# A change to a kernel

A Trainium2 kernel in raw Bass. Each change is traced through the code before it is run; then its result is given, and at the end why.

## The inputs

From the reference program:

~~~python
D_MODEL = 1024
BATCH = 1
SEQ = 512
DEPTH = 1
GRID_W = 64
MEM_LEN = 256
HEAD_DIM = 64
NA_HEADS = 8
NA_WIDTH = NA_HEADS * HEAD_DIM
CONV_WIDTH = D_MODEL - NA_WIDTH
MIX_WIDTH = NA_WIDTH + CONV_WIDTH
CONV_K = 3
NA_WIN_ROWS = 8
NA_WIN_COLS = 16
MEM_HEADS = 4
MEM_HEAD_DIM = 128
MEM_WIDTH = MEM_HEADS * MEM_HEAD_DIM
N_EXPERTS = 16
EC_CAPACITY_FACTOR = 2
EXPERT_FF = 2048
LN_EPS = 1e-5
DN_ALPHA = (2 * DEPTH) ** 0.25
DN_BETA = (8 * DEPTH) ** -0.25
kernel_name = "hybrid_na2d_shortconv_memxattn_ecmoe"
_drawn_inputs = setup_inputs
def setup_inputs(seed: int = 0) -> dict:
    key = jax.random.key(seed)
    ks = jax.random.split(key, 20)
    nrm = lambda k, shape, scale: jax.random.normal(k, shape, jnp.float32) * scale
    L = DEPTH
    return {
        "x": nrm(ks[0], (BATCH, SEQ, D_MODEL), 1.0),
        "mem": nrm(ks[1], (BATCH, MEM_LEN, D_MODEL), 1.0),
        "w_in": nrm(ks[2], (L, D_MODEL, 3 * NA_WIDTH + 3 * CONV_WIDTH), D_MODEL ** -0.5),
        "na_rpb": nrm(ks[3], (L, NA_HEADS, 2 * NA_WIN_ROWS - 1, 2 * NA_WIN_COLS - 1), 0.1),
        "conv_w": nrm(ks[4], (L, CONV_K, CONV_WIDTH), CONV_K ** -0.5),
        "w_mix_out": nrm(ks[5], (L, MIX_WIDTH, D_MODEL), MIX_WIDTH ** -0.5 * DN_BETA),
        "ln1_g": 1.0 + nrm(ks[6], (L, D_MODEL), 0.02),
        "ln1_b": nrm(ks[7], (L, D_MODEL), 0.02),
        "w_mem_q": nrm(ks[8], (L, D_MODEL, MEM_WIDTH), D_MODEL ** -0.5),
        "w_mem_k": nrm(ks[9], (L, D_MODEL, MEM_WIDTH), D_MODEL ** -0.5),
        "w_mem_v": nrm(ks[10], (L, D_MODEL, MEM_WIDTH), D_MODEL ** -0.5),
        "w_mem_out": nrm(ks[11], (L, MEM_WIDTH, D_MODEL), MEM_WIDTH ** -0.5 * DN_BETA),
        "ln2_g": 1.0 + nrm(ks[12], (L, D_MODEL), 0.02),
        "ln2_b": nrm(ks[13], (L, D_MODEL), 0.02),
        "w_router": nrm(ks[14], (L, D_MODEL, N_EXPERTS), D_MODEL ** -0.5),
        "w_exp_gate": nrm(ks[15], (L, N_EXPERTS, D_MODEL, EXPERT_FF), D_MODEL ** -0.5),
        "w_exp_up": nrm(ks[16], (L, N_EXPERTS, D_MODEL, EXPERT_FF), D_MODEL ** -0.5),
        "w_exp_down": nrm(ks[17], (L, N_EXPERTS, EXPERT_FF, D_MODEL), EXPERT_FF ** -0.5 * DN_BETA),
        "ln3_g": 1.0 + nrm(ks[18], (L, D_MODEL), 0.02),
        "ln3_b": nrm(ks[19], (L, D_MODEL), 0.02),
    }
def setup_inputs(seed=0):
    import zlib
    import numpy as np
    out = dict(_drawn_inputs(seed))
    spreads = {}
    factors = {'na_rpb': 8.0,
     'ln1_b': 2.804,
     'ln3_g': 24.741,
     'ln3_b': 24.153,
     'ln2_g': 2.678,
     'ln2_b': 3.719}
    for name, (base, spread) in spreads.items():
        noise = np.random.default_rng([zlib.crc32(name.encode()), seed]).standard_normal(out[name].shape)
        drawn = base * np.exp(spread * noise) if base else spread * noise
        out[name] = __import__('jax').numpy.asarray(drawn.astype(out[name].dtype))
    for name, factor in factors.items():
        out[name] = (out[name] * factor).astype(out[name].dtype)
    return out
~~~

## The kernel

This version passes the check below. Parts that the changes do not touch are left out, as marked.

~~~python
from contextlib import ExitStack
import concourse.bass as bass
import numpy as np
from concourse import mybir
F32 = mybir.dt.float32
F32R = mybir.dt.float32r
ALU = mybir.AluOpType
ACT = mybir.ActivationFunctionType
AX = mybir.AxisListType.X
P = 128
D, S, M = 1024, 512, 256
KT, TT, MT = D // P, S // P, M // P
GRID_W, ROWS = 64, S // 64
# ... lines 14 to 16 left out
E, CAP, FF = 16, 64, 2048
PAIRS = E // 2
ALPHA = float(2 ** 0.25)
EPS = 1e-5
FMIN = float(np.finfo(np.float32).min)
SLOT = 4096
# ... lines 23 to 32 left out
    return "xT" if j in IN_XT else FIRST_SLOT[j]
USED_FIRST = {j: max(m for m in range(j) if m not in (EARLY, SCATTERED) and place(m) == place(j))
              for j in range(FIRST_LOTS, CPP)}
def landings(j):
# ... lines 37 to 43 stand in the diff
C_SWAP = C_BELOW + 128
C_SEL = C_SWAP + 2 * E
C_ALL = C_SEL + 4 * E
def shape_constants():
    c = np.zeros((P, C_ALL), np.float32)
    i = np.arange(P)
    row, at = i % ROWS, i % ROWS * GRID_W + i // ROWS
    c[:, C_ID:C_ID + P] = i[:, None] == i[None, :]
    c[:, C_TRI:C_TRI + P] = at[:, None] <= at[None, :]
    c[:, C_UPTO:C_UPTO + P] = row[:, None] <= row[None, :]
    c[:, C_BELOW:C_BELOW + P] = row[:, None] < row[None, :]
    c[:, C_SWAP:C_SWAP + 2 * E] = i[:, None] == (np.arange(2 * E)[None, :] + E) % (2 * E)
# ... lines 56 to 63 stand in the diff
KIND = (0, 1, 1, 2)
PJ_MK, PJ_MV, PJ_C, PJ_H, PJ_B, PJ_OUT, PJ_MQ = 8, 12, 14, 18, 22, 26, 34
PJ_X1_LOGITS, PJ_ROUTER_T, PJ_ROUTER, PJ_MO = 42, 43, 44, 45
TN_NA, TN_X1, TN_MP, TN_AFF, TN_MASK = 0, 16, 24, 32, 33
# ... lines 68 to 72 left out
EP = 32
PIECES = 32
PIECE_CHUNK = [c for c in range(8) for _ in range(4)]
V_PIECES, MK_PIECES, MV_PIECES, CONV_PIECES = range(8, 12), range(12, 16), range(16, 20), range(20, 32)
PIECE_PJ = list(range(8)) + [None for _ in V_PIECES] + list(range(PJ_MK, PJ_MV)) + [None for _ in MV_PIECES] \
    + list(range(PJ_C, PJ_OUT))
# ... lines 79 to 90 left out
def build(nc, x, x_turned, mem_turned, dense, na_bias, conv_w, ln1_g, ln1_b,
          ln2_g, ln2_b, router, experts, ln3_g, ln3_b, consts, out):
    with ExitStack() as ctx:
        def sb(name, *shape):
            return ctx.enter_context(nc.sbuf_tensor(name, [P, *shape], F32))
        def sem(name):
            return ctx.enter_context(nc.semaphore(name))
        ring = sb("ring", SLOTS * SLOT)
        res = sb("res", TT, D)
        xT = sb("xT", KT, S)
        yt = sb("yt", SLOT)
        work = sb("work", 6 * 512)
        kv = sb("kv", 2048)
        ln = sb("ln", 2, D)
        cst = sb("cst", C_N)
# ... lines 106 to 109 left out
        def parts(name, tensor, at, *shape):
            return nc.alloc_sbuf_tensor_at(name, [P, *shape], F32R, offset=nc.lookup_mloc(tensor).addr + 4 * at)
# ... lines 112 to 140 left out
        ident = cst[:, C_ID:C_ID + P]
        y_acc = xT[:, :, :].rearrange("p k t -> p (k t)").rearrange("p (t d) -> p t d", t=TT)
        xeT = yt[:, 0:1024].rearrange("p (k n) -> p k n", k=KT)
        hidT = yt[:, 1024:1536].rearrange("p (s n) -> p s n", s=4)
        ye = yt[:, 1536:2560]
        scat = yt[:, 2560:3072].rearrange("p (t n) -> p t n", t=TT)
        pick = yt[:, 3072:3584].rearrange("p (t e n) -> p t e n", t=TT, e=2)
        pick_g = yt[:, 3584:4096].rearrange("p (t e n) -> p t e n", t=TT, e=2)
        last_hidT = [hidT, work[:, 0:512].rearrange("p (s n) -> p s n", s=4)]
        last_y = ye[:, 0:512]
        last_rows, last_g, last_b = work[:, 2048:2560], work[:, 2560:3072], kv[:, 512:1024]
        half_sum = kv[:, 1024:1152]
        of_token = cst[:, C_HALF_ROW:C_HALF_ROW + 2 * TT].rearrange("p (t n) -> p t n", t=TT)
        ln3_rows = [work[0:1, 2048:3072], kv[0:1, 1024:2048]]
        silu = [work[:, 512 * b:512 * b + 512] for b in range(2)]
        hid = [work[:, 1024 + 512 * b:1536 + 512 * b] for b in range(2)]
# ... lines 157 to 179 stand in the diff
        nmax = [stat[:, 2 * b:2 * b + 2] for b in range(2)]
        ssum = [stat[:, 4 + 2 * b:6 + 2 * b] for b in range(2)]
        rsum = [stat[:, 8 + 2 * b:10 + 2 * b] for b in range(2)]
        bn = stat[:, 12:24].rearrange("p (a n) -> p a n", a=2)
        var_eps = stat[:, 26:27]
        def rstd(t):
            return stat[:, 44 + t:45 + t]
# ... lines 187 to 194 left out
        pj, ps, pt, pv = bank[0:2], bank[2:4], bank[4:6], bank[6:8]
# ... lines 196 to 203 left out
        ln_in = sem("ln_in")
# ... lines 205 to 217 left out
        gate_kept, gathered, xe_kept = sem("gate_kept"), sem("gathered"), sem("xe_kept")
# ... lines 219 to 221 left out
        turned = sem("turned")
        turn_kept = [sem(f"turn_kept{b}") for b in range(2)]
# ... lines 224 to 229 left out
        var_ready, gained, rstd_ready, normed = (sem(n) for n in ("var_ready", "gained", "rstd_ready", "normed"))
        vec = sem("vec")
        logits_done, lmaxed, lexped, aff_ready, chosen_ready, ranked = (
            sem(n) for n in ("logits_done", "lmaxed", "lexped", "aff_ready", "chosen_ready", "ranked"))
# ... lines 234 to 243 stand in the diff
        scat_turned, scat_kept, last_ye, last_mixed, last_kept = (
            sem(n) for n in ("scat_turned", "scat_kept", "last_ye", "last_mixed", "last_kept"))
        slots_found, slots_kept, ln_spread, ln_halved, rows_laid = (
# ... lines 247 to 314 left out
        def _(sp):
# ... lines 316 to 320 left out
            def load_rooms(j, rooms, landed):
                for row, cols, room in rooms:
                    sp.dma_start(room, exp_src(0, j)[:, row, cols]).then_inc(landed, 16)
# ... lines 324 to 356 left out
            for c, done in ((6, 15), (7, 19), (CH_OUT, 23), (CH_OUT + 1, 27)):
                sp.wait_ge(lo_split, done)
                load_pre(c)
            sp.wait_ge(maxed, NU - 1)
            sp.dma_start(res[:], x.rearrange("(t p) d -> p t d", p=P)).then_inc(res_in, 16)
# ... lines 362 to 377 left out
            sp.dma_start(late, consts[:, C_N:C_ALL]).then_inc(late_in, 16)
# ... lines 379 to 386 left out
            sp.wait_ge(turned, TN_MASK + 1)
            sp.wait_ge(above_ready, 1)
            load_rooms(EARLY, early_in_choice, early_in)
            sp.wait_ge(normed, 2 * TT)
# ... lines 391 to 400 left out
            for row, to in zip((ln3_g, ln3_b), ln3_rows):
                sp.dma_start(to, row).then_inc(ln_in, 16)
# ... lines 403 to 415 left out
            for t in range(TT):
                sp.wait_ge(normed, 2 * TT + t + 1)
# ... lines 418 to 421 left out
        def _(pool):
            nc.gpsimd.memset(neg_half, -0.5).then_inc(half_set, 1)
            for a in range(2):
                k = slice(4 * a, 4 * a + 4)
                pool.wait_ge(first_hi, a + 1)
                nc.gpsimd.tensor_tensor(piece[:, 0, 1, k, :], raw_piece(0)[:, k, :], piece[:, 0, 0, k, :].bitcast(F32),
                                        ALU.subtract).then_inc(first_lo, 1)
            def out_low(g):
# ... lines 430 to 433 left out
                nc.gpsimd.tensor_tensor(lo, raw, hi.bitcast(F32), ALU.subtract).then_inc(out_lo_pool, 1)
            for p in range(1, PIECES):
                pool.wait_ge(hi_split, p)
                nc.gpsimd.tensor_tensor(piece[:, p % 2, 1, :, :], raw_piece(p), piece[:, p % 2, 0, :, :].bitcast(F32),
                                        ALU.subtract).then_inc(lo_split, 1)
# ... lines 439 to 441 left out
            def inverse_std(n):
                pool.wait_ge(var_ready, n + 1)
                nc.gpsimd.tensor_tensor(rstd(n % TT), var_eps, neg_half, ALU.pow).then_inc(rstd_ready, 1)
            for g in POOL_GROUPS[len(POOL_EARLY):]:
                out_low(g)
            for n in range(2 * TT):
                inverse_std(n)
                for g in range(2 * n, min(2 * n + 2, MQ_GROUPS)):
                    k = slice(2 * g, 2 * g + 2)
                    pool.wait_ge(mq_hi_split, g + 1)
                    nc.gpsimd.tensor_tensor(mq_w[1][:, k, :], pre_chunk(CH_MQ)[:, k, :], mq_w[0][:, k, :].bitcast(F32),
                                            ALU.subtract).then_inc(mq_lo_split, 1)
                if n == TT - 1:
                    for h in range(MO_GROUPS):
# ... lines 456 to 461 stand in the diff
                                        ALU.mult).then_inc(y_started, 1)
            pool.wait_ge(ln_in, 32 * 3)
            for a in range(2):
                nc.gpsimd.partition_broadcast(ln[:, a, :], ln3_rows[a]).then_inc(ln_spread, 1)
# ... lines 466 to 482 left out
        def _(act):
            def load_ln(g, b):
                act.dma_start(ln[:, 0, :], g.to_broadcast([P, D])).then_inc(ln_in, 16)
                act.dma_start(ln[:, 1, :], b.to_broadcast([P, D])).then_inc(ln_in, 16)
# ... lines 487 to 491 left out
            def split(p):
# ... lines 493 to 498 left out
                nc.scalar.activation(piece[:, p % 2, 0, :, :], raw_piece(p), ACT.Copy).then_inc(hi_split, 1)
            def keep_turn(n, dst):
                act.wait_ge(turned, n + 1)
                nc.scalar.activation(dst, pt[n % 2][:, :].rearrange("p (a b) -> p a b", a=4), ACT.Copy)\
                    .then_inc(turn_kept[n % 2], 1)
            def keep_proj(n, dst, width=512):
                act.wait_ge(projected, n + 1)
                nc.scalar.activation(dst, pj[n % 2][:, 0:width], ACT.Copy).then_inc(proj_kept[n % 2], 1)
            def split_x(k):
                act.wait_ge(x_in[k // 2], 16)
                nc.scalar.activation(x_hi[:, k, :], x_raw[:, k, :], ACT.Copy).then_inc(x_hi_kept, 1)
            def split_first(a):
                k = slice(4 * a, 4 * a + 4)
                act.wait_ge(first_in, 16)
                nc.scalar.activation(piece[:, 0, 0, k, :], raw_piece(0)[:, k, :], ACT.Copy).then_inc(first_hi, 1)
# ... lines 514 to 521 left out
            nc.scalar.activation(edge_x[0].rearrange("p k (s t) -> p k s t", s=2), edge_tokens(x_raw), ACT.Copy)                .then_inc(edge_hi_kept, 1)
# ... lines 523 to 535 left out
            for a in range(2):
                k = slice(4 * a, 4 * a + 4)
                nc.scalar.activation(m_hi[:, k, :], memT[:, k, :], ACT.Copy).then_inc(mem_hi_split, 1)
# ... lines 539 to 541 left out
            for a in range(2):
                nc.scalar.activation(vp[:, a, :], px[a][:, :], ACT.Copy).then_inc(v_kept_act, 1)
            def keep_att(hp):
                act.wait_ge(pv_done, 4 * hp + 4)
                nc.scalar.activation(y_hi[:, hp, :], pv[hp % 2][:, :], ACT.Copy).then_inc(att_hi, 1)
            def split_out(g):
                raw, hi, _ = out_group(g)
                nc.scalar.activation(hi, raw, ACT.Copy).then_inc(out_hi, 1)
            for u in range(NU):
                act.wait_ge(maxed, u + 1)
                if u >= 2:
                    act.wait_ge(turned, TN_NA + u - 1)
# ... lines 554 to 566 left out
                for n in FILL[u]:
# ... lines 568 to 574 left out
                    elif n >= PJ_B:
                        act.wait_ge(conv_gated, n - PJ_B + 1)
                        nc.scalar.activation(y_hi[:, 4 + n - PJ_B, :], pj[n % 2][:, :], ACT.Copy).then_inc(conv_hi, 1)
# ... lines 578 to 601 left out
            for g in range(MQ_GROUPS):
                k = slice(2 * g, 2 * g + 2)
                nc.scalar.activation(mq_w[0][:, k, :], pre_chunk(CH_MQ)[:, k, :], ACT.Copy).then_inc(mq_hi_split, 1)
            def keep_x1(t):
                for a in range(2):
                    n = TN_X1 + 2 * t + a
                    act.wait_ge(turned, n + 1)
                    nc.scalar.activation(x_hi[:, 4 * a:4 * a + 4, P * t:P * t + P],
                                         pt[n % 2][:, :].rearrange("p (a b) -> p a b", a=4), ACT.Copy).then_inc(x1_hi, 1)
            def mem_exp(v):
                b = v % 2
                act.wait_ge(maxed, NU + v + 1)
                act.wait_ge(turned, TN_MP + v - 1 if v >= 2 else TN_NA + NU)
# ... lines 615 to 632 left out
            for h in range(MH):
                keep_proj(PJ_MQ + 4 + h, cq[:, h, 256:512], 256)
                nc.scalar.activation(mo_w[0][:, h, :], pre_chunk(CH_MO)[:, h, :], ACT.Copy).then_inc(mo_hi_split, 1)
            keep_proj(PJ_X1_LOGITS, x1_logits)
            keep_proj(PJ_ROUTER_T, router_t)
            act.wait_ge(normed, TT)
            load_ln(ln2_g, ln2_b)
            for v in range(MU):
                if v >= 2:
                    act.wait_ge(pv_done, NU + v - 1)
                keep_turn(TN_MP + v, prT[v % 2])
                if v + 2 < MU:
                    mem_exp(v + 2)
# ... lines 646 to 653 stand in the diff
                act.wait_ge(exp_used, i * CPP + (CPE * e + 4 * g + 3))
                nc.scalar.activation(silu[g], bank[2 * g][:, :], ACT.Silu).then_inc(silu_done, 1)
            def keep_hidden(i, e, g, to):
                act.wait_ge(hid_turned, i * 4 + (2 * e + g + 1))
                nc.scalar.activation(to, bank[4][:, :].rearrange("p (s n) -> p s n", s=4), ACT.Copy).then_inc(hidT_kept, 1)
            def experts(i, last=False):
                for e in range(1 if last else 2):
# ... lines 661 to 665 left out
                    if last:
                        nc.scalar.activation(last_y, bank[5][:, :], ACT.Copy).then_inc(last_ye, 1)
                        act.wait_ge(ln_spread, 2)
                        for a, to in enumerate((last_g, last_b)):
                            for n in range(2):
                                h = slice(64 * n, 64 * n + 64)
                                nc.scalar.activation(to[h, :], ln[h, a, 512 * n:512 * n + 512], ACT.Copy).then_inc(ln_halved, 1)
                        continue
                    for n in range(2):
                        nc.scalar.activation(ye[64 * e:64 * e + 64, 512 * n:512 * n + 512],
                                             bank[5][64 * n:64 * n + 64, :], ACT.Copy).then_inc(ye_kept, 1)
# ... lines 677 to 683 left out
        def _(pe):
            def turn(n, blocks):
                if n >= 2:
                    pe.wait_ge(turn_kept[n % 2], n // 2)
                for a, (src, rows, cols) in enumerate(blocks):
                    mm = nc.tensor.transpose(pt[n % 2][0:cols, a * P:a * P + rows], src, ident[0:rows, 0:rows])
                mm.then_inc(turned, 1)
# ... lines 691 to 704 left out
            def keep_clock(n):
                for _ in range(n):
                    nc.tensor.matmul(pv[0][:, 0:128], ident, cst[:, 0:128], start=True, stop=True)
            def turns_kept(n):
                for b in range(2):
                    pe.wait_ge(turn_kept[b], n // 2 + 1)
            def v_from_x(p):
                hi, lo = (piece[:, p % 2, h].rearrange("p k n -> p (k n)").rearrange("p (k n) -> p k n", k=2)
                          for h in range(2))
                k0 = 2 * (p - V_PIECES[0])
# ... lines 715 to 772 left out
            def mem_v(p):
                hi, lo = (piece[:, p % 2, h].rearrange("p k n -> p (k n)").rearrange("p (k n) -> p k n", k=2)
                          for h in range(2))
                k0 = 2 * (p - MV_PIECES[0])
# ... lines 777 to 796 left out
            def na_scores(u):
# ... lines 798 to 803 left out
                for j in range(2):
                    h = slice(64 * j, 64 * j + 64)
                    at = M * (u % 2)
# ... lines 807 to 868 left out
            def turn_res(first, t, done):
                pe.wait_ge(normed, done)
# ... lines 871 to 910 left out
            def mem_pv(v):
                t, hp = divmod(v, 2)
                n = TN_MP + v
                pe.wait_ge(turn_kept[n % 2], n // 2 + 1)
# ... lines 915 to 942 left out
            def router_through_x1():
                n = PJ_X1_LOGITS
                pe.wait_ge(proj_kept[n % 2], n // 2)
                pe.wait_ge(router_scaled, 1)
# ... lines 947 to 951 left out
                router_products(n, lambda k: pre_chunk(CH_MO_T)[:, k, :], True, True).then_inc(projected, 1)
            def router_turned():
                n = PJ_ROUTER
# ... lines 955 to 961 stand in the diff
            turn_res(TN_X1, 3, 4)
            mem_scores(0)
            mem_scores(1)
# ... lines 965 to 981 left out
            for part, o in enumerate((o_hi, o_lo)):
                for h in range(MH):
                    mm = nc.tensor.matmul(ps[1][EP * h:EP * h + EP, :], wo_router[:, h, :], o[:, h, :].bitcast(F32),
# ... lines 985 to 996 stand in the diff
            pe.wait_ge(aff_ready, 1)
            turn(TN_AFF, [(aff[:, 2 * b:2 * b + 2, :].rearrange("p t e -> p (t e)"), P, 2 * E) for b in range(2)])
# ... lines 999 to 1029 stand in the diff
                elif first and j == EARLY:
                    pe.wait_ge(early_in, 16 * len(early))
                elif first and j == SCATTERED:
                    pe.wait_ge(scattered_in, 16 * len(scattered))
                elif first and j in IN_XT:
                    pe.wait_ge(xT_in, 16 * (IN_XT.index(j) + 2))
                elif first:
# ... lines 1037 to 1041 left out
            def turn_scat():
                pe.wait_ge(picked, PAIRS + 1)
# ... lines 1044 to 1095 left out
            def scatter_before(i, cs):
                for c in cs:
# ... lines 1098 to 1100 left out
                    else:
                        pe.wait_ge(mix_kept, i * MIX + (c - MIX))
                    mm = nc.tensor.matmul(pv[(c + 1) % 2][:, :], scat[:, t, :], ye[:, 512 * n:512 * n + 512],
                                          start=True, stop=True)
# ... lines 1105 to 1114 stand in the diff
                        if not first:
                            pe.wait_ge(mix_kept, i * MIX)
                        for t in range(TT):
                            mm = nc.tensor.transpose(pv[0][:, P * t:P * t + P], pick_g[:, t].rearrange("p e n -> p (e n)"),
                                                     ident)
                        mm.then_inc(mixed, 1)
                    for g in range(2):
                        if not first or e:
                            pe.wait_ge(hid_ready, i * 4 + (2 * e + g - 1))
# ... lines 1124 to 1134 stand in the diff
                                pe.wait_ge(xe_kept, i * 2 + 2)
# ... lines 1136 to 1141 stand in the diff
                                                          exp_rhs(j, first, k, c), start=kk == 0, stop=kk == KT - 1)
                                if first and k == 1 and j in [USED_FIRST[m] for m in IN_HALVES]:
                                    mm.then_inc(half_used, 1)
# ... lines 1145 to 1167 left out
                    for g in range(2):
# ... lines 1169 to 1172 left out
                        if e and g == 0:
                            pe.wait_ge(half_picked, i + 2)
# ... lines 1175 to 1195 left out
        def _(dve):
            links = [0]
            def link(ins):
                links[0] += 1
                ins.then_inc(vec, 1)
                dve.wait_ge(vec, links[0])
            def keep_turn(n, dst):
                dve.wait_ge(turned, n + 1)
                nc.vector.tensor_copy(dst, pt[n % 2][:, :].rearrange("p (a b) -> p a b", a=4))\
                    .then_inc(turn_kept[n % 2], 1)
            nc.vector.memset(kv[:, 0:512], 1.0).then_inc(ones_set, 1)
# ... lines 1207 to 1211 left out
            nc.vector.tensor_tensor(edge_x[1].rearrange("p k (s t) -> p k s t", s=2), edge_tokens(x_raw),
                                    edge_x[0].rearrange("p k (s t) -> p k s t", s=2).bitcast(F32), ALU.subtract)                .then_inc(edge_lo_kept, 1)
# ... lines 1214 to 1220 left out
            def taps(m, second):
                y, u = taps_out[:, m, :], uT[:, m, :]
                def add(to, of, tap):
# ... lines 1224 to 1286 left out
            def variance(t, nth):
                link(nc.vector.bn_aggr(mv_of(t), bn.rearrange("p a n -> p (a n)")))
                if nth:
                    dve.wait_ge(rstd_ready, nth)
                nc.vector.tensor_scalar(var_eps, mv_of(t)[:, 1:2], EPS, None, ALU.add).then_inc(var_ready, 1)
            def gain(buf, t, nth):
                dve.wait_ge(ln_in, 32 * (nth // TT + 1))
                row = buf[:, t, :]
                nc.vector.scalar_tensor_tensor(row, row, mv_of(t)[:, 0:1], ln[:, 0, :], ALU.subtract, ALU.mult)\
                    .then_inc(gained, 1)
            def shift(buf, t, nth):
                dve.wait_ge(gained, nth + 1)
                dve.wait_ge(rstd_ready, nth + 1)
                row = buf[:, t, :]
                nc.vector.scalar_tensor_tensor(row, row, rstd(t), ln[:, 1, :], ALU.mult, ALU.add).then_inc(normed, 1)
# ... lines 1302 to 1307 left out
            def scale_router():
# ... lines 1309 to 1313 left out
                last.then_inc(router_scaled, 1)
# ... lines 1315 to 1322 left out
            def x1_low(t):
                for a in range(2):
                    n = TN_X1 + 2 * t + a
                    dve.wait_ge(x1_hi, 2 * t + a + 1)
                    nc.vector.tensor_tensor(y_lo[:, 4 * a:4 * a + 4, P * t:P * t + P],
                                            pt[n % 2][:, :].rearrange("p (a b) -> p a b", a=4),
                                            x_hi[:, 4 * a:4 * a + 4, P * t:P * t + P].bitcast(F32), ALU.subtract)\
                        .then_inc(turn_kept[n % 2], 1)
# ... lines 1331 to 1340 left out
            def mem_max(v):
# ... lines 1342 to 1345 left out
                nc.vector.tensor_scalar(nmax[b], nmax[b], float(P) ** -0.5, None, ALU.mult).then_inc(maxed, 1)
            mem_max(0)
            mem_max(1)
            def mem_low(v):
                t, hp = divmod(v, 2)
                at = (slice(None), slice(2 * hp, 2 * hp + 2), slice(P * t, P * t + P))
                dve.wait_ge(mem_hi, v + 1)
                nc.vector.tensor_tensor(o_lo[at], pv[v % 2][:, 0:256].rearrange("p (j n) -> p j n", j=2),
                                        o_hi[at].bitcast(F32), ALU.subtract).then_inc(att_kept[v % 2], 1)
            normalise(NU)
            for v in range(MU):
# ... lines 1357 to 1375 left out
                if v == 5:
                    norm(res, t, TT + t)
            variance(1, TT + 1)
            gain(res, 1, TT + 1)
            mem_low(MU - 1)
            add_half(PJ_MO, 2, 0)
            shift(res, 1, TT + 1)
            add_half(PJ_MO, 2, 1)
            variance(2, TT + 2)
            gain(res, 2, TT + 2)
# ... lines 1386 to 1403 stand in the diff
            link(nc.vector.tensor_reduce(lmax, aff, AX, ALU.max))
            nc.vector.tensor_tensor(aff, aff, per_tile(lmax), ALU.subtract).then_inc(lmaxed, 1)
            dve.wait_ge(lexped, 1)
            link(nc.vector.tensor_reduce(lsum, aff, AX, ALU.add))
# ... lines 1408 to 1420 stand in the diff
                if r == rounds - 1:
                    nc.vector.max(top8, values).then_inc(lists_ready, 1)
                    break
# ... lines 1424 to 1448 stand in the diff
            ranks = bass.AP(ranks.tensor, ranks.offset, [list(ranks.ap[0]), [0, 2 * TT], [1, CAP]])
            one = pick.rearrange("p t e n -> p (t e) n")
            one_g = pick_g.rearrange("p t e n -> p (t e) n")
            def picks(i):
                def by_slot(a):
                    v = a[:, bass.ds(i, 1)]
                    return bass.AP(v.tensor, v.offset, [list(v.ap[0]), [1, 2 * TT], [0, CAP]])
                nc.vector.tensor_tensor(one, ranks, by_slot(rank), ALU.is_equal).then_inc(half_picked, 1)
                dve.wait_ge(half_picked, i + 1)
                nc.vector.tensor_tensor(one_g, one, by_slot(gate), ALU.mult).then_inc(picked, 1)
            def norm_sums(t):
                for a in range(2):
                    link(nc.vector.bn_stats(bn[:, a, :], y_acc[:, t, 512 * a:512 * a + 512]))
                norm(y_acc, t, 2 * TT + t)
            def keep_gathered(i):
                for a in range(2):
                    dve.wait_ge(gathered, i * 2 + (a + 1))
                    nc.vector.tensor_copy(xeT[:, 4 * a:4 * a + 4, :], pv[a][:, :].rearrange("p (k n) -> p k n", k=4))\
                        .then_inc(xe_kept, 1)
            def experts(i, last=False):
                def gated_twice():
                    v, w = pick[:, :, 0:1, :], gate[:, LAST, :, 0:1]
                    nc.vector.tensor_tensor(
                        pick_g, bass.AP(v.tensor, v.offset, [list(v.ap[0]), [2 * CAP, TT], [0, 2], [1, CAP]]),
                        bass.AP(w.tensor, w.offset, [list(w.ap[0]), [2, TT], [0, 2], [0, CAP]]), ALU.mult).then_inc(picked, 1)
                def keep_scat():
                    dve.wait_ge(scat_turned, 1)
                    nc.vector.tensor_copy(scat, pv[0][:, :].rearrange("p (t n) -> p t n", t=TT)).then_inc(scat_kept, 1)
                def keep_slots():
                    dve.wait_ge(slots_found, 1)
                    nc.vector.tensor_tensor(half_row[:, :], pv[1][:, 0:1], cst[:, C_HALF:C_HALF + 1], ALU.add)
                    nc.vector.tensor_copy(slot_gate, pv[1][:, 1:2]).then_inc(slots_kept, 1)
                def set_half_sum():
# ... lines 1482 to 1485 left out
                    nc.vector.tensor_scalar(half_sum, half_sum, 0.5, None, ALU.mult).then_inc(half_sum_set, 1)
                def add_last(t):
                    dve.wait_ge(last_mixed, t + 1)
                    for n in range(2):
                        y = y_acc[:, t, 512 * n:512 * n + 512]
                        nc.vector.tensor_tensor(y, pv[n][:, :], y, ALU.add).then_inc(last_kept, 1)
                if last:
                    nc.vector.tensor_copy(of_token[:, :, 1:2], gate[:, LAST, :, 1:2]).then_inc(gates_set, 1)
# ... lines 1494 to 1497 left out
                for e in range(2):
                    if e and last:
                        dve.wait_ge(y_started, 2)
                    elif e:
                        dve.wait_ge(mixed, i * MIX + 1)
                        nc.vector.tensor_copy(scat, pv[0][:, :].rearrange("p (t n) -> p t n", t=TT)).then_inc(mix_kept, 1)
                        picks(i + 1)
                    for g in range(2):
# ... lines 1506 to 1513 left out
                        else:
                            nc.vector.tensor_tensor(hid[g], bank[2 * g + 1][:, :], silu[g], ALU.mult).then_inc(hid_ready, 1)
# ... lines 1516 to 1524 left out
                keep_gathered(i + 1)
                dve.wait_ge(y_started, 2)
                for c in range(2 * TT):
                    t, n = divmod(c, 2)
# ... lines 1529 to 1537 stand in the diff
            dve.wait_ge(exp_used, LAST * CPP + CPP)
            link(nc.vector.bn_stats(bn[:, 0, :], bank[5][:, :]))
            nc.vector.bn_aggr(half_mv, bn[:, 0, :]).then_inc(half_stats, 1)
            dve.wait_ge(halves_joined, 1)
            dve.wait_ge(half_stats, 1)
            nc.vector.tensor_copy(row_mv[:, 0:1], bank[4][:, 0:1])
            link(nc.vector.tensor_scalar(row_mv[:, 1:2], bank[4][:, 1:2], EPS, None, ALU.add))
            link(nc.vector.tensor_tensor(row_off, half_mv[:, 0:1], row_mv[:, 0:1], ALU.subtract))
            nc.vector.scalar_tensor_tensor(row_var, row_off, row_off, row_mv[:, 1:2], ALU.mult, ALU.add).then_inc(row_var_ready, 1)
            dve.wait_ge(ln_halved, 4)
            nc.vector.scalar_tensor_tensor(last_rows, bank[5][:, :], row_mv[:, 0:1], last_g, ALU.subtract, ALU.mult)\
# ... lines 1549 to 1551 left out
            nc.vector.scalar_tensor_tensor(last_rows, last_rows, row_rstd, last_b, ALU.mult, ALU.add).then_inc(rows_normed, 1)
# ... lines 1553 to 1562 left out
def bias_table(rpb):
    i = np.arange(P)
    x = np.arange(16)
    cols = [np.where(x < 8, x, 48 + x)] + [16 * n - 8 + x for n in (1, 2, 3)]
# ... lines 1567 to 1587 left out
    return np.stack([c.reshape(P, SLOT) for c in chunks])
# ... lines 1589 to 1618 left out
~~~

## The check

Each version is built for the chip and then run in the instruction-level simulator with its race detector on. The run must end, and the outputs must be finite and agree with the reference within bounds. A version can fail by a data race, a semaphore race, a deadlock, NaN or inf, wrong values, a read of memory that it has not written, or a refusal by the build. The simulator fills memory that was never written with NaN and refuses most reads of bytes that still belong to an earlier tile. The race detector takes semaphore waits and drains, with what follows from them, as order. Queue order serves between TensorE's matmuls and transposes, except in the row-tile case below; on another engine it does not order a compute instruction's write after an earlier compute instruction's read, whatever the distance. It also counts as data races, when nothing orders them, two engines on one PSUM bank and 32-partition quadrant, reads included; two matmuls from different row tiles of one tiling mode into one bank and quadrant; and two Pool instructions in which different Q7 cores both read or both write the same 16 partitions, the cores being counted from each operand's start partition. A wait on an engine's compute instruction covers its earlier compute instructions. Most reads of SBUF or PSUM bytes last written under another tensor's name are refused, padding included.

## Change 1, to the kernel above

~~~diff
--- before.py
+++ after.py
@@ -37,7 +37,7 @@
     return sum(2 if m in IN_HALVES else 1 for m in FIRST_SLOT if m <= j and FIRST_SLOT[m] == FIRST_SLOT[j])
 C_ID, C_TRI, C_ONE, C_RANK = 0, 128, 256, 384
 C_SUM = C_RANK + CAP
-C_HALF_ROW = C_SUM + 2 * E
+C_HALF_ROW = C_SUM + E
 C_HALF = C_HALF_ROW + 2 * 4
 C_N = C_HALF + 1
 C_UPTO, C_BELOW = C_N, C_N + 128
@@ -56,8 +56,7 @@
     c[:, C_SEL:C_SEL + 4 * E] = i[:, None] % E == np.arange(4 * E)[None, :] % E
     c[:, C_ONE:C_ONE + P] = 1
     c[:, C_RANK:C_RANK + CAP] = np.arange(1, CAP + 1)
-    for n, of in enumerate((1, ALPHA)):
-        c[:, C_SUM + n * E:C_SUM + n * E + E] = np.where(i[:, None] % EP == np.arange(E)[None, :], of, 0)
+    c[:, C_SUM:C_SUM + E] = i[:, None] % EP == np.arange(E)[None, :]
     c[:, C_HALF_ROW:C_HALF_ROW + 2 * TT:2] = 2 * (P * np.arange(TT)[None, :] + i[:, None])
     c[:, C_HALF] = i // 64
     return c
@@ -157,23 +156,25 @@
         rank = kv[:, 0:64].rearrange("p (i t e) -> p i t e", i=PAIRS, t=TT)
         gate = kv[:, 64:128].rearrange("p (i t e) -> p i t e", i=PAIRS, t=TT)
         aff = kv[:, 128:192].rearrange("p (t e) -> p t e", t=TT)
-        mask_tok = kv[:, 192:320].rearrange("p (a n) -> p a n", a=2)
         ranked_tok = kv[:, 320:448].rearrange("p (a n) -> p a n", a=2)
         halves = slice(0, 2 * E)
-        afft, left = work[halves, 0:256], work[halves, 256:512]
+        left = work[halves, 256:512]
         lists, least = work[halves, 512:513 + CAP], work[halves, 580:581 + CAP]
         chosen = work[halves, 1024:1536].rearrange("p (a n) -> p a n", a=2)
-        threshold, above, above_of = work[halves, 700:701], work[halves, 704:705], kv[halves, 448:512]
+        threshold, above = work[halves, 700:701], work[halves, 704:705]
         late = yt[:, 0:C_ALL - C_N]
         def late_const(at, width):
             return late[:, at - C_N:at - C_N + width]
+        tri_r, one_r = parts("tri_r", cst, C_TRI, P), parts("one_r", cst, C_ONE, P)
+        mask_r, above_r = parts("mask_r", kv, 192, 2, TT * E), parts("above_r", kv, 448, 64)
+        upto_r, below_r = parts("upto_r", yt, C_UPTO - C_N, P), parts("below_r", yt, C_BELOW - C_N, P)
         router_w = wr[:, 0:KT * EP].rearrange("p (k e) -> p k e", k=KT)
         ln2_cols = [wr[:, KT * EP + KT * n:KT * EP + KT * n + KT] for n in range(2)]
         router_t, x1_logits, o_logits = work[:, 0:512], work[:, 512:1024], work[:, 1024:1536]
         wo_router = work[:, 0:MH * EP].rearrange("p (h e) -> p h e", h=MH)
         biased = work[:, 0:KT * EP].rearrange("p (k e) -> p k e", k=KT)
         col_sums = stat[:, 64:96]
-        sum_groups = [cst[:, C_SUM + n * E:C_SUM + n * E + E] for n in range(2)]
+        sum_groups = cst[:, C_SUM:C_SUM + E]
         router_sums = stat[:, 64:96].rearrange("p (a e) -> p a e", a=2)
         def mv_of(t):
             return stat[:, 96 + 2 * t:98 + 2 * t]
@@ -234,10 +235,13 @@
         half_picked, picked, mixed, mix_kept = (sem(n) for n in ("half_picked", "picked", "mixed", "mix_kept"))
         silu_done, hid_ready, hid_turned, hidT_kept, ye_kept = (
             sem(n) for n in ("silu_done", "hid_ready", "hid_turned", "hidT_kept", "ye_kept"))
+        tables_rounded, gt_ready, two_gathered, two_kept, half_one = (
+            sem(n) for n in ("tables_rounded", "gt_ready", "two_gathered", "two_kept", "half_one"))
+        last_scaled, last_shifted = sem("last_scaled"), sem("last_shifted")
         stored = sem("stored")
         mem_v_used, mem_hi_split, mem_lo_split = sem("mem_v_used"), sem("mem_hi_split"), sem("mem_lo_split")
-        router_scaled, x1_part_done, o_logits_done, o_logits_kept = (
-            sem(n) for n in ("router_scaled", "x1_part_done", "o_logits_done", "o_logits_kept"))
+        router_scaled, o_logits_done, o_logits_kept = (
+            sem(n) for n in ("router_scaled", "o_logits_done", "o_logits_kept"))
         late_in, top_round, lists_ready, swapped, above_ready = (
             sem(n) for n in ("late_in", "top_round", "lists_ready", "swapped", "above_ready"))
         last_in = {j: [sem(f"last_in{j}_{n}") for n in range(count)] for j, count in LAST_PARTS.items()}
@@ -456,6 +460,14 @@
                         pool.wait_ge(mo_hi_split, h + 1)
                         nc.gpsimd.tensor_tensor(mo_w[1][:, h, :], pre_chunk(CH_MO)[:, h, :],
                                                 mo_w[0][:, h, :].bitcast(F32), ALU.subtract).then_inc(mo_lo_split, 1)
+            row = res[:, TT - 1, :]
+            pool.wait_ge(rstd_ready, 2 * TT)
+            pool.wait_ge(ln_in, 32 * 2)
+            nc.gpsimd.tensor_scalar(row, row, mv_of(TT - 1)[:, 0:1], rstd(TT - 1), ALU.subtract, ALU.mult).then_inc(last_scaled, 1)
+            pool.wait_ge(last_scaled, 1)
+            nc.gpsimd.tensor_tensor(row, row, ln[:, 0, :], ALU.mult).then_inc(gained, 1)
+            pool.wait_ge(gained, 2 * TT)
+            nc.gpsimd.tensor_tensor(row, row, ln[:, 1, :], ALU.add).then_inc(normed, 1)
             pool.wait_ge(exp_used, IN_XT[-1] + 1)
             for a in range(2):
                 nc.gpsimd.tensor_scalar(y_acc[:, 2 * a:2 * a + 2, :], res[:, 2 * a:2 * a + 2, :], ALPHA, None,
@@ -646,8 +658,10 @@
                 if v:
                     keep_mem(v - 1)
             keep_mem(MU - 1)
-            act.wait_ge(o_logits_done, 1)
-            nc.scalar.activation(o_logits, ps[1][:, :], ACT.Copy).then_inc(o_logits_kept, 1)
+            act.wait_ge(late_in, 16)
+            for to, of in ((tri_r, cst[:, C_TRI:C_TRI + P]), (one_r, cst[:, C_ONE:C_ONE + P]),
+                           (upto_r, late_const(C_UPTO, P)), (below_r, late_const(C_BELOW, P))):
+                nc.scalar.activation(to[:, :], of, ACT.Copy).then_inc(tables_rounded, 1)
             act.wait_ge(lmaxed, 1)
             nc.scalar.activation(aff, aff, ACT.Exp).then_inc(lexped, 1)
             def keep_silu(i, e, g):
@@ -955,7 +969,7 @@
                 for b in range(2):
                     pe.wait_ge(proj_kept[b], (n + 1 - b) // 2)
                 for h in range(MH):
-                    nc.tensor.matmul(pj[n % 2][:, E * h:E * h + E], router_t[:, P * h:P * h + P], sum_groups[0],
+                    nc.tensor.matmul(pj[n % 2][:, E * h:E * h + E], router_t[:, P * h:P * h + P], sum_groups,
                                      start=True, stop=True)
                 nc.tensor.matmul(pj[n % 2][:, E * MH:E * MH + 2 * E], cst[:, C_ONE:C_ONE + P], col_sums, start=True,
                                  stop=True).then_inc(projected, 1)
@@ -985,12 +999,9 @@
                                           start=part == 0, stop=part == 1)
             mm.then_inc(o_logits_done, 1)
             for t in range(TT):
-                mm = nc.tensor.matmul(ps[0][:, E * t:E * t + E], x1_logits[:, P * t:P * t + P], sum_groups[1], start=True,
-                                      stop=True)
-            mm.then_inc(x1_part_done, 1)
-            pe.wait_ge(o_logits_kept, 1)
-            for t in range(TT):
-                mm = nc.tensor.matmul(ps[1][:, E * t:E * t + E], o_logits[:, P * t:P * t + P], sum_groups[0], start=True,
+                if t % 2 == 0:
+                    pe.wait_ge(o_logits_kept, t // 2 + 1)
+                mm = nc.tensor.matmul(ps[0][:, E * t:E * t + E], o_logits[:, P * t:P * t + P], sum_groups, start=True,
                                       stop=True)
             mm.then_inc(logits_done, 1)
             keep_clock(10)
@@ -999,31 +1010,38 @@
             keep_clock(7)
             for r in range(CAP // 8 - 1):
                 pe.wait_ge(top_round, r + 1)
-                keep_clock(3)
+                keep_clock(3 if r < CAP // 8 - 2 else 1)
             pe.wait_ge(lists_ready, 1)
             pe.wait_ge(late_in, 16)
             nc.tensor.matmul(ps[0][halves, 0:1 + CAP], late_const(C_SWAP, 2 * E)[halves, :], lists, start=True, stop=True)\
                 .then_inc(swapped, 1)
             keep_clock(5)
-            pe.wait_ge(chosen_ready, 1)
-            turn(TN_MASK, [(chosen[:, a, P * b:P * b + P], 2 * E, P) for a in range(2) for b in range(2)])
+            pe.wait_ge(turn_kept[TN_MASK % 2], TN_MASK // 2)
+            for a, ready in enumerate((gt_ready, chosen_ready)):
+                pe.wait_ge(ready, 1)
+                for b in range(2):
+                    at = P * (2 * a + b)
+                    mm = nc.tensor.transpose(pt[TN_MASK % 2][:, at:at + 2 * E], chosen[:, a, P * b:P * b + P], ident[halves, halves])
+            mm.then_inc(turned, 1)
+            pe.wait_ge(tables_rounded, 4)
             pe.wait_ge(above_ready, 1)
             pe.wait_ge(turn_kept[TN_MASK % 2], TN_MASK // 2 + 1)
             ranks = ps[1][:, 0:2 * TT * E].rearrange("p (a n) -> p a n", a=2)
             n = TT * E
-            nc.tensor.matmul(ranks, cst[:, C_TRI:C_TRI + P], mask_tok, start=True, stop=False)
+            nc.tensor.matmul(ranks, tri_r[:, :], mask_r[:, :, :], start=True, stop=False)
             for d in range(1, TT):
-                nc.tensor.matmul(ranks[:, :, E * d:n], late_const(C_UPTO, P), mask_tok[:, :, 0:n - E * d], start=False, stop=False)
-                nc.tensor.matmul(ranks[:, :, 0:n - E * d], late_const(C_BELOW, P), mask_tok[:, :, E * d:n], start=False, stop=False)
-            nc.tensor.matmul(ranks[:, 1, :], cst[halves, C_ONE:C_ONE + P], above_of, start=False, stop=True).then_inc(ranked, 1)
+                nc.tensor.matmul(ranks[:, :, E * d:n], upto_r[:, :], mask_r[:, :, 0:n - E * d], start=False, stop=False)
+                nc.tensor.matmul(ranks[:, :, 0:n - E * d], below_r[:, :], mask_r[:, :, E * d:n], start=False, stop=False)
+            nc.tensor.matmul(ranks[:, 1, :], one_r[halves, :], above_r[halves, :], start=False, stop=True).then_inc(ranked, 1)
             keep_clock(6)
-            def gather(k0, k1):
+            def gather(k0, k1, to=pv, wait_halves=False):
                 for k in range(k0, k1):
                     for t in range(TT):
-                        mm = nc.tensor.matmul(pv[k // 4][:, P * (k % 4):P * (k % 4) + P], res[:, t, P * k:P * k + P],
+                        if wait_halves and k == k0 and t == TT // 2:
+                            pe.wait_ge(half_picked, 1)
+                        mm = nc.tensor.matmul(to[k // 4][:, P * (k % 4):P * (k % 4) + P], res[:, t, P * k:P * k + P],
                                               pick[:, t].rearrange("p e n -> p (e n)"), start=t == 0, stop=t == TT - 1)
-                if k1 % 4 == 0:
-                    mm.then_inc(gathered, 1)
+                mm.then_inc(*((gathered, 1) if k1 % 4 == 0 else (two_gathered, 1)))
             def expert_in(i, j, first, last=False):
                 if last:
                     pe.wait_ge(one_in[j % SLOTS], 16 * (j // SLOTS + 1))
@@ -1105,10 +1123,10 @@
                     mm.then_inc(mixed, 1)
             def pair(i, first=False, last=False):
                 if first:
-                    pe.wait_ge(half_picked, 1)
+                    pe.wait_ge(half_one, 1)
                     pe.wait_ge(normed, 2 * TT)
-                    gather(0, 4)
-                    gather(4, 5)
+                    gather(0, 2, to=pt, wait_halves=True)
+                    gather(2, 4)
                 for e in range(2):
                     if e and not last:
                         pe.wait_ge(picked, i + 1)
@@ -1124,11 +1142,11 @@
                         for n in range(4):
                             j = CPE * e + 4 * g + n
                             if j == 0:
-                                pe.wait_ge(xe_kept, i * 2 + 1)
-                                if not first:
+                                if first:
+                                    pe.wait_ge(two_kept, 1)
+                                else:
+                                    pe.wait_ge(xe_kept, i * 2 + 1)
                                     pe.wait_ge(xe_kept, i * 2 + 2)
-                            if j == 1 and first:
-                                gather(5, 8)
                             if j in (2, 3) and not first:
                                 scatter_before(i, range(TT) if j == 2 else range(TT, 2 * TT))
                             if j == 2:
@@ -1136,6 +1154,10 @@
                             expert_in(i, j, first, last)
                             for k in range(4):
                                 kk = 4 * (n // 2) + k
+                                if first and j == 0 and k == 2:
+                                    pe.wait_ge(xe_kept, 1)
+                                if first and j == 1 and k == 2:
+                                    gather(4, 8)
                                 for c in range(2):
                                     mm = nc.tensor.matmul(bank[2 * g + n % 2][64 * c:64 * c + 64, :],
                                                           xeT[:, kk, 64 * e:64 * e + 64],
@@ -1386,18 +1408,19 @@
             for a in range(2):
                 add_half(PJ_MO, 3, a)
             variance(3, TT + 3)
-            shift(res, 2, TT + 2)
-            lg = ps[0][:, 0:TT * E].rearrange("p (t e) -> p t e", t=TT)
+            dve.wait_ge(o_logits_done, 1)
+            for a in range(2):
+                at = slice(256 * a, 256 * a + 256)
+                nc.vector.scalar_tensor_tensor(o_logits[:, at], x1_logits[:, at], ALPHA, ps[1][:, at], ALU.mult, ALU.add)\
+                    .then_inc(o_logits_kept, 1)
             def per_tile(a, step=1):
                 return bass.AP(a.tensor, a.offset, [list(a.ap[0]), [step, TT], [0, E]])
             def per_expert(n):
                 v = router_sums[:, n, :]
                 return bass.AP(v.tensor, v.offset, [list(v.ap[0]), [0, TT], [1, E]])
             link(nc.vector.tensor_tensor(aff, per_expert(0), per_tile(mv_of(0), 2), ALU.mult))
-            dve.wait_ge(x1_part_done, 1)
-            link(nc.vector.tensor_tensor(aff, lg, aff, ALU.subtract))
             dve.wait_ge(logits_done, 1)
-            link(nc.vector.tensor_tensor(aff, ps[1][:, 0:TT * E].rearrange("p (t e) -> p t e", t=TT), aff, ALU.add))
+            link(nc.vector.tensor_tensor(aff, ps[0][:, 0:TT * E].rearrange("p (t e) -> p t e", t=TT), aff, ALU.subtract))
             dve.wait_ge(rstd_ready, 2 * TT)
             link(nc.vector.tensor_tensor(aff, aff, per_tile(rstd(0)), ALU.mult))
             link(nc.vector.tensor_tensor(aff, aff, per_expert(1), ALU.add))
@@ -1408,13 +1431,9 @@
             link(nc.vector.reciprocal(lrec, lsum))
             nc.vector.tensor_tensor(aff, aff, per_tile(lrec), ALU.mult).then_inc(aff_ready, 1)
             dve.wait_ge(aff_ready, 1)
-            nc.vector.tensor_copy(gate.rearrange("p i t e -> p t i e"), aff.rearrange("p t (i e) -> p t i e", e=2))\
-                .then_inc(gate_kept, 1)
-            gain(res, TT - 1, 2 * TT - 1)
             link(nc.vector.memset(lists[:, 0:1], 2.0))
             dve.wait_ge(turned, TN_AFF + 1)
-            nc.vector.tensor_copy(afft, pt[TN_AFF % 2][halves, 0:256]).then_inc(turn_kept[TN_AFF % 2], 1)
-            dve.wait_ge(turn_kept[TN_AFF % 2], TN_AFF // 2 + 1)
+            afft = pt[TN_AFF % 2][halves, 0:256]
             rounds = CAP // 8
             for r in range(rounds):
                 top8, values = lists[:, 8 * r + 1:8 * r + 9], left if r else afft
@@ -1424,25 +1443,36 @@
                 link(nc.vector.max(top8, values))
                 nc.vector.match_replace(left, top8, values, -1.0).then_inc(top_round, 1)
                 dve.wait_ge(top_round, r + 1)
+            def shift_half(t, a):
+                row, cols = res[:, t, 512 * a:512 * a + 512], slice(512 * a, 512 * a + 512)
+                return nc.vector.scalar_tensor_tensor(row, row, rstd(t), ln[:, 1, cols], ALU.mult, ALU.add)
+            dve.wait_ge(gained, 2 * TT - 1)
+            dve.wait_ge(rstd_ready, 2 * TT - 1)
+            shift_half(TT - 2, 0).then_inc(last_shifted, 1)
             dve.wait_ge(lists_ready, 1)
             dve.wait_ge(swapped, 1)
             other = ps[0][halves, 0:1 + CAP]
             other = bass.AP(other.tensor, other.offset + CAP, [list(other.ap[0]), [-1, 1 + CAP]])
             link(nc.vector.tensor_tensor(least, lists, other, ALU.min))
             link(nc.vector.tensor_reduce(threshold, least, AX, ALU.max))
-            link(nc.vector.tensor_scalar(chosen[:, 0, :], afft, threshold, None, ALU.is_gt))
+            nc.vector.tensor_scalar(chosen[:, 0, :], afft, threshold, None, ALU.is_gt).then_inc(gt_ready, 1)
             nc.vector.tensor_scalar(chosen[:, 1, :], afft, threshold, None, ALU.is_equal).then_inc(chosen_ready, 1)
+            dve.wait_ge(gt_ready, 1)
             link(nc.vector.tensor_reduce(above, chosen[:, 0, :], AX, ALU.add))
             dve.wait_ge(late_in, 16)
-            nc.vector.tensor_scalar(above_of, late_const(C_SEL, TT * E)[halves, :], above, None, ALU.mult).then_inc(above_ready, 1)
+            nc.vector.tensor_scalar(above_r[halves, :], late_const(C_SEL, TT * E)[halves, :], above, None, ALU.mult).then_inc(above_ready, 1)
             dve.wait_ge(turned, TN_MASK + 1)
-            nc.vector.tensor_copy(mask_tok.rearrange("p a (b n) -> p a b n", b=2),
+            nc.vector.tensor_copy(mask_r[:, :, :].rearrange("p a (b n) -> p a b n", b=2),
                                   pt[TN_MASK % 2][:, :].rearrange("p (a b n) -> p a b n", a=2, b=2)[:, :, :, 0:2 * E])\
                 .then_inc(turn_kept[TN_MASK % 2], 1)
-            shift(res, TT - 1, 2 * TT - 1)
+            dve.wait_ge(last_shifted, 1)
+            shift_half(TT - 2, 1).then_inc(normed, 1)
+            nc.vector.tensor_copy(gate.rearrange("p i t e -> p t i e"), aff.rearrange("p t (i e) -> p t i e", e=2))\
+                .then_inc(gate_kept, 1)
             dve.wait_ge(ranked, 1)
             dve.wait_ge(turn_kept[TN_MASK % 2], TN_MASK // 2 + 1)
-            link(nc.vector.tensor_tensor(ranked_tok, ps[1][:, 0:2 * TT * E].rearrange("p (a n) -> p a n", a=2), mask_tok, ALU.mult))
+            link(nc.vector.tensor_tensor(ranked_tok, ps[1][:, 0:2 * TT * E].rearrange("p (a n) -> p a n", a=2),
+                                         mask_r[:, :, :].bitcast(F32), ALU.mult))
             in_pairs = [ranked_tok[:, a, :].rearrange("p (t i e) -> p t i e", t=TT, e=2) for a in range(2)]
             link(nc.vector.tensor_tensor(rank.rearrange("p i t e -> p t i e"), in_pairs[0], in_pairs[1], ALU.add))
             ranks = cst[:, C_RANK:C_RANK + CAP]
@@ -1529,9 +1559,26 @@
                     dve.wait_ge(mixed, i * MIX + (c + 2))
                     y = y_acc[:, t, 512 * n:512 * n + 512]
                     nc.vector.tensor_tensor(y, pv[(c + 1) % 2][:, :], y, ALU.add).then_inc(mix_kept, 1)
-            dve.wait_ge(gate_kept, 1)
-            picks(0)
-            keep_gathered(0)
+            def first_picks():
+                for a, done in enumerate((half_one, half_picked)):
+                    at = slice(4 * a, 4 * a + 4)
+                    v = rank[:, 0:1, 2 * a:2 * a + 2, :]
+                    by_slot = bass.AP(v.tensor, v.offset, [list(v.ap[0]), [1, 4], [0, CAP]])
+                    of = bass.AP(ranks.tensor, ranks.offset, [list(ranks.ap[0]), [0, 4], [1, CAP]])
+                    nc.vector.tensor_tensor(one[:, at, :], of, by_slot, ALU.is_equal).then_inc(done, 1)
+                dve.wait_ge(half_one, 1)
+                dve.wait_ge(half_picked, 1)
+                dve.wait_ge(gate_kept, 1)
+                v = gate[:, 0:1]
+                by_slot = bass.AP(v.tensor, v.offset, [list(v.ap[0]), [1, 2 * TT], [0, CAP]])
+                nc.vector.tensor_tensor(one_g, one, by_slot, ALU.mult).then_inc(picked, 1)
+            first_picks()
+            dve.wait_ge(two_gathered, 1)
+            nc.vector.tensor_copy(xeT[:, 0:2, :], pt[0][:, 0:256].rearrange("p (k n) -> p k n", k=2)).then_inc(two_kept, 1)
+            dve.wait_ge(gathered, 1)
+            nc.vector.tensor_copy(xeT[:, 2:4, :], pv[0][:, 256:512].rearrange("p (k n) -> p k n", k=2)).then_inc(xe_kept, 1)
+            dve.wait_ge(gathered, 2)
+            nc.vector.tensor_copy(xeT[:, 4:8, :], pv[1][:, :].rearrange("p (k n) -> p k n", k=4)).then_inc(xe_kept, 1)
             with dve.Fori(0, LAST) as i:
                 experts(i)
             experts(LAST, last=True)
~~~

### Trace

1. Hunks in order.
 - C_SUM shrinks from 2E to E columns; C_HALF_ROW, C_HALF, C_N and late offsets move by 16.
 - `mask_tok`, `above_of`, SBUF `afft` go. F32R aliases arrive: tri_r, one_r (cst), mask_r, above_r (kv), upto_r, below_r (yt).
 - New semaphores; x1_part_done goes.
 - Pool takes gain and shift of row tile 3 of `res`.
 - ACT drops the o_logits copy and rounds four tables in place.
 - PE: logits in ps[0], mask turn opened up, F32R rank matmuls, gather reshaped through pt.
 - DVE: o_logits fused, afft read from PSUM, row tile 2 shifted in halves, first_picks, three xeT copies.

2. Constants. C_SUM=448, C_HALF_ROW=464, C_HALF=472, C_N=473, C_UPTO=473, C_BELOW=601, C_SWAP=729. `upto_r` sits at yt offset 0 and `below_r` at 128, matching `late_const`. `late = yt[:, 0:C_ALL - C_N]` follows. All consistent.

3. Aliases. `parts` allocates at an address over cst, kv, yt. Most reads of bytes last written under another tensor's name are refused. Who reads `cst[:, C_TRI...]` or `cst[:, C_ONE...]` afterwards under the name cst? Printed C_ONE uses: the router matmul `cst[:, C_ONE:C_ONE + P], col_sums` is earlier. `keep_clock` reads `cst[:, 0:128]`, C_ID only. Later C_ONE users could be in unprinted lines (1044 to 1095); the old last printed user, `cst[halves, C_ONE:C_ONE + P]`, becomes one_r. The last tile's spreading may use other tables; unseen.

4. Is the ACT rounding of one_r ordered after PE's read of `cst[:, C_ONE]` in router_turned? That matmul increments `projected`; ACT's `keep_proj(PJ_ROUTER_T...)` waits for n=43, index 44, not PJ_ROUTER=44. But DVE must use PJ_ROUTER's sums before later work; ACT rounds after `keep_mem(MU - 1)`, whose awaited PE products come much later in PE order. `pe` queue order: a wait on a later PE instruction covers earlier ones. The router_turned call site is unprinted, though router_turned needs ACT's proj_kept, and the o products that follow keep_mem use wo_router, over router_t's columns, which DVE writes after router_turned. Closed as far as printed lines go.

5. `act.wait_ge(late_in, 16)` orders the DMA into yt before ACT. The DMA's issue is by sp. Does PE's C_SWAP read overlap the rounded regions? C_SWAP is column 256 of late; no. DVE's C_SEL is column 288; no. tables_rounded counts 4; PE waits 4. Fine.

6. mask_r at kv 192..319 and above_r 448..511 on all 128 partitions; DVE writes `above_r[halves, :]` and PE reads `above_r[halves, :]`. Bytes match. mask_r is written in full: out view "p a (b n)", b=2, n=32, from pt. The transposes write `pt[1][:, at:at+32]` with at=128(2a+b), for input [32,128], output [128,32]. Source view (a b n) with n=128, first 32 taken. Good. TN_MASK=33, odd, so pt[1]; TN_AFF=32, pt[0].

7. afft now lives in pt[0][0:32, 0:256]. Turn TN_AFF's turn_kept[0] increment is removed. Who next waits on turn_kept[0]? `turn` for n=34 would, but none is printed. `pe.wait_ge(turn_kept[TN_MASK % 2], 16)` concerns bank parity 1 and n=31. For n=33, kept 17 comes from the mask copy. `turns_kept(n)` calls are unprinted; with n=33 or 32 would demand turn_kept[0] >= 17. Counts for even turns before TN_AFF: n=0..30, 16 turns. A call printed does not exist in the expert part; in lines 1044-1095 nothing is visible. Its natural use is earlier, before NA or memory products borrow banks.

8. pt[0] lifetime: `gather(0, 2, to=pt, ...)` writes pt[0] columns 0..255 after `half_one`, which DVE raises after its last afft read. Safe. The mask turn writes pt[1] while DVE reads pt[0]: different banks. pt=bank[4:6], so pt[0] is bank[4], pt[1] bank[5]. Does keep_clock write pv[0]=bank 6? Yes, untouched by afft. Does anything write bank 4 before DVE reads two_kept? `hid_turned` into bank[4] follows the first expert's chunks, behind xeT use, which waits `two_kept`. Fine.

9. VectorE with PSUM inputs: max of values=afft in PSUM; match_replace in0 unprinted form `left, top8, values`; one PSUM tensor at most each. The scalar_tensor_tensor for o_logits has x1_logits SBUF and ps[1] PSUM. `tensor_tensor(aff, ps[0]..., aff)`: one PSUM. `chosen = afft > threshold`: one PSUM, scalar in SBUF. Legal.

10. Aliasing in work: afft's old columns 0..255 under partitions 0..31 become free. left is 256..511, lists 512..576, chosen 1024..1535. o_logits is 1024..1535, written by DVE and read by PE; chosen is written after logits_done, whose wait precedes. lists and x1_logits overlap at 512: read by the same DVE earlier and through waits on o_logits_kept → PE → logits_done. Ordered.

11. Logits algebra. Old: aff = (ps0 − aff)+ps1 with ps0 = ALPHA-weighted x1. New: o_logits = ALPHA·x1 + ps[1], summed by groups, minus aff. Same value. PE waits o_logits_kept 1 at t=0, 2 at t=2; halves are 256 columns, t=0,1. Right. ps[0] was used by mem_scores earlier; DVE's and ACT's reads of it finish before the o products through prior waits. DVE reads ps[1] while PE writes ps[0]: different banks. x1_logits is written by ACT's `keep_proj(PJ_X1_LOGITS, ...)`; the DVE read needs an ACT ordering. o_logits_done is PE, which waited ACT increments after that keep_proj, so transitive order holds. The earlier reader of work 1024..1535 was the mem work, if any; ordered by the same chain.

12. Pool row 3. `gain` formerly waited ln_in 64 for the second layer: Pool waits 32*2. The row's `add_half(PJ_MO,3,a)` writes precede `variance(3,...)`, whose var_ready covers them; Pool's own inverse_std waited it, plus rstd_ready 8. mv_of(3) is covered too. gained: DVE gains total 7, Pool waits 2*TT=8. But can Pool's increment reach `gained` before DVE's seventh? Pool's gained comes after var_ready 8, raised by DVE after gain(res,2). With `gained` waits by shift: nth+1 = 7 for tile 2, DVE's own seventh versus Pool's: is DVE's gain(2) complete when Pool increments? variance(3) is issued after it on DVE, and a wait on var_ready 8 covers earlier DVE instructions. So ordered; the 7 is met only by DVE's. Good.

13. normed: previously shift(2) is the 7th, then shift(3) the 8th. Now Pool's increment and DVE's `shift_half(TT - 2, 1).then_inc(normed, 1)` are unordered, giving 7 and 8 in either order. Is there a wait at 7? Printed waits: turn_res with done 4, ACT `normed, TT`, sp and PE `2*TT`, later 2*TT+t+1. A wait at 8 needs both. Does the final-layer increment reach 8 early? No, experts come after PE's 8. Is `normed` 6 raised earlier? shift(res,1) gives 6. No racing threshold.

14. Does DVE's later norm use ln or rstd while Pool reads them? rstd for layer 3 comes from inverse_std elsewhere. ln overwritten by Pool itself after `ln_in` 96, with partition_broadcast, same engine: a write after earlier reads on Pool needs order. ln[:,1] was read by Pool's shift add, DVE's shift_half. y_started/exp_used: Pool waits exp_used, which follows PE's wait of normed 8, raised by both. Closed by `pe.wait_ge(normed, 2 * TT)`. The y_acc tensor_scalar reading res is covered likewise.

15. Pool's last add, in place, waits its own `gained` 8; tensor_tensor waits last_scaled. Good. tensor_scalar with [P,1] scalars is elementwise; Pool on SBUF only.

16. shift_half(2,0) waits gained 7 and rstd_ready 7. Second half after last_shifted 1. It is DVE; normed's wait at 8 covers half 0. No overlap.

17. top8 loop's last round: max reads left, then `lists_ready`. Then `least`, threshold linked. chosen0 increments gt_ready; PE starts transposing chosen[:,0] while DVE writes chosen[:,1]: disjoint bytes. PE waits turn_kept[1] ≥16 first: n=31's keep gives 16. Row `ident[halves, halves]` is 32×32. Good. The `turned` count becomes 34. `gate_kept` copy now after the mask copy, reading aff, also PE-turned: reads only.

18. first_picks: half_one, half_picked(1). Later picks(i+1) increments half_picked to i+2 and waits `half_picked, i + 1` for its own i: picks(1) waits 2. Count intact: first_picks gives 1. picked 1. rank's link precedes. `one[:, at]`, at = t pairs (t e): entries 0..3 = t 0,1. gather waits half_picked at k=0,t=2. rank stride: v step [1,4] matches (t,e) flattened. Good.

19. F32R matmuls: moving `mask_r[:, :, 0:n - E*d]` has a free size 2·(64−16d), at least 32; even. Masks and tables are 0/1 exact; above up to 64 exact. `ranks[:, 1, :]` uses partitions 0..31 only. Values fine in rounded form; DVE and ACT write F32R outputs as rounded producers.

20. gather(2,4) writes pv[0] 256..511 and increments gathered 1; DVE reads it. gather(0,2) two_gathered. gather(4,8) writes pv[1], gathered 2. Question: keep_gathered(i+1) waits gathered (i+1)*2+1=3: count 2 after first. xe_kept 1, 2: at i=0 `xe_kept, i*2+2`=2 for j=2. Matches. With n//2: j=0 uses kk 0..3; k==2 waits xe_kept 1; j=1 also kk 0..3 and k==2 issues gather(4,8) amid an open accumulation in banks 2g+1, other banks from pv[1]. Fine. keep_clock's write of pv[0] then gather: all PE. pair(0) e loop `pe.wait_ge(picked...)` unaffected. Bank 4/5 reads: `pt[1]` not written by gather(0,2), k//4=0.

21. xeT lies on yt 0..1023, where upto_r, below_r live: DVE's writes follow `two_gathered`, after PE's rank matmuls; later reads are under yt's name after full rewriting: xeT 0:2 covers columns 0..255. C_SEL read by DVE itself at 288..351; xeT 2:4 (256..511) is written behind `gathered`, which PE issues after the DVE-raised half_one. Ordered.

22. Weighing. The riskiest new access is PE's F32R reads of in-place rounded tables; `pe.wait_ge(tables_rounded, 4)` closes it. The remaining doubts are the two normed increments, closed by all waits standing at 8, and unprinted C_ONE or turns_kept users. No fault found; a pass is forecast.

Verdict before the run: it passes the check (chance of passing: 73 in 100).

### Result

The version passed the check. It also gave the right result on a Trainium2 chip.

## Why change 1 passed

A near version read memory that it had not written, or went out of bounds:

~~~text
RuntimeError: Attempt to read data for sbuf tensor kv (id: 11) accessed memory that's potentially conflicting with
  - mask_r_74 (line 110, 
~~~

From that version to this one:

~~~diff
--- before.py
+++ after.py
@@ -157,5 +157,4 @@
         gate = kv[:, 64:128].rearrange("p (i t e) -> p i t e", i=PAIRS, t=TT)
         aff = kv[:, 128:192].rearrange("p (t e) -> p t e", t=TT)
-        mask_tok = kv[:, 192:320].rearrange("p (a n) -> p a n", a=2)
         ranked_tok = kv[:, 320:448].rearrange("p (a n) -> p a n", a=2)
         halves = slice(0, 2 * E)
@@ -1036,10 +1035,10 @@
             nc.tensor.matmul(ranks[:, 1, :], one_r[halves, :], above_r[halves, :], start=False, stop=True).then_inc(ranked, 1)
             keep_clock(6)
-            def gather(k0, k1, wait_halves=False):
+            def gather(k0, k1, to=pv, wait_halves=False):
                 for k in range(k0, k1):
                     for t in range(TT):
                         if wait_halves and k == k0 and t == TT // 2:
                             pe.wait_ge(half_picked, 1)
-                        mm = nc.tensor.matmul(pv[k // 4][:, P * (k % 4):P * (k % 4) + P], res[:, t, P * k:P * k + P],
+                        mm = nc.tensor.matmul(to[k // 4][:, P * (k % 4):P * (k % 4) + P], res[:, t, P * k:P * k + P],
                                               pick[:, t].rearrange("p e n -> p (e n)"), start=t == 0, stop=t == TT - 1)
                 mm.then_inc(*((gathered, 1) if k1 % 4 == 0 else (two_gathered, 1)))
@@ -1127,5 +1126,5 @@
                     pe.wait_ge(half_one, 1)
                     pe.wait_ge(normed, 2 * TT)
-                    gather(0, 2, wait_halves=True)
+                    gather(0, 2, to=pt, wait_halves=True)
                     gather(2, 4)
                 for e in range(2):
@@ -1473,5 +1472,6 @@
             dve.wait_ge(ranked, 1)
             dve.wait_ge(turn_kept[TN_MASK % 2], TN_MASK // 2 + 1)
-            link(nc.vector.tensor_tensor(ranked_tok, ps[1][:, 0:2 * TT * E].rearrange("p (a n) -> p a n", a=2), mask_tok, ALU.mult))
+            link(nc.vector.tensor_tensor(ranked_tok, ps[1][:, 0:2 * TT * E].rearrange("p (a n) -> p a n", a=2),
+                                         mask_r[:, :, :].bitcast(F32), ALU.mult))
             in_pairs = [ranked_tok[:, a, :].rearrange("p (t i e) -> p t i e", t=TT, e=2) for a in range(2)]
             link(nc.vector.tensor_tensor(rank.rearrange("p i t e -> p t i e"), in_pairs[0], in_pairs[1], ALU.add))
@@ -1575,5 +1575,5 @@
             first_picks()
             dve.wait_ge(two_gathered, 1)
-            nc.vector.tensor_copy(xeT[:, 0:2, :], pv[0][:, 0:256].rearrange("p (k n) -> p k n", k=2)).then_inc(two_kept, 1)
+            nc.vector.tensor_copy(xeT[:, 0:2, :], pt[0][:, 0:256].rearrange("p (k n) -> p k n", k=2)).then_inc(two_kept, 1)
             dve.wait_ge(gathered, 1)
             nc.vector.tensor_copy(xeT[:, 2:4, :], pv[0][:, 256:512].rearrange("p (k n) -> p k n", k=2)).then_inc(xe_kept, 1)
~~~

The rule comes from the check: most reads of bytes last written under another tensor's name are refused. `mask_r` is a separate F32R allocation laid over `kv` columns 192 to 319. DVE's `nc.vector.tensor_copy(mask_r[:, :, :]...` writes those bytes under the name mask_r, and every later read must use it. PE does so with `mask_r[:, :, :]`. DVE's multiply into `ranked_tok` does so with `mask_r[:, :, :].bitcast(F32)`, which keeps the name and changes only the element type.

The near version kept `mask_tok`, a view of `kv`, and multiplied by it. Its message names both sides: a read for `kv` conflicting with `mask_r_74`. The one printed read that fits is that multiply.

The same step also moved the first gather to `pt`. In the near version `gather(0, 2, wait_halves=True)` filled `pv[0]`, `two_gathered` rose, and DVE copied `pv[0][:, 0:256]` while `gather(2, 4)` could still write columns 256 to 511 of that bank. The check and the Trainium skill's PSUM page both make two engines on one bank and quadrant a conflict, disjoint columns included. That version stopped at the `kv` read, so the conflict is not run. With `to=pt` the copy reads bank 4 and PE writes bank 6.

The trace in hindsight. Step 3 states the deciding name rule but applies it only to `cst`. Step 6 matches the `mask_r` bytes, yet no step follows them to DVE's multiply into `ranked_tok`; step 22 calls the rounded tables the riskiest access instead. Step 8 shows `pt[0]` free but not why `pv[0]` would not serve.

Three false phrases. Step 9 calls the `match_replace` form unprinted, but the diff prints `nc.vector.match_replace(left, top8, values, -1.0)`. Step 19 says that `ranks[:, 1, :]` uses partitions 0..31 only: that holds for the operands `one_r[halves, :]` and `above_r[halves, :]`, while the output spans all 128 partitions. Step 22: "closed by all waits standing at 8". Printed `normed` waits also stand at 4 (`act.wait_ge(normed, TT)`, and `pe.wait_ge(normed, done)` for `turn_res(TN_X1, 3, 4)`) and at 9 to 12 (`2 * TT + t + 1`); none printed stands at 7, the value that matters.

Steps 4 and 11 lean on left-out lines for the `one_r` and `x1_logits` order. The simulator pass settles those doubts, the later `C_ONE` users and `turns_kept` for the check.

To carry over. When a change overlays a new named allocation on an old tensor, follow every later reader of those bytes, on each engine, and check that it uses the writer's name. When a PSUM result is split for early copying, check that the next matmul goes to another bank or quadrant than the copy reads, or is ordered after the copy.
